# A change to a kernel

A Trainium2 kernel in Tile. Each change is traced through the code before it is run; then its result is given, and at the end why.

## The inputs

From the reference program:

~~~python
D_MODEL = 1024
BATCH = 1
SEQ = 2048
DEPTH = 1
N_META = 16
MIX_WIDTH = D_MODEL
POOL_WIDTH = MIX_WIDTH // 2
POOL_WINDOWS = (2, 4, 8, 16)
POOL_GROUPS = len(POOL_WINDOWS)
POOL_GROUP_DIM = POOL_WIDTH // POOL_GROUPS
ATTN_WIDTH = MIX_WIDTH - POOL_WIDTH
N_HEADS = 4
V_DIM = ATTN_WIDTH // N_HEADS
QK_DIM = V_DIM // 2
QK_COLS = N_HEADS * 2 * QK_DIM
IN_COLS = POOL_WIDTH + 2 * QK_COLS + ATTN_WIDTH
D_FF = 2816
CONV_WIDTH = 3
Q_BLOCK = 128
EPS = 1e-6
kernel_name = "hymba_pool_diffattn_convglu"
_drawn_inputs = setup_inputs
def setup_inputs(seed: int = 0) -> dict:
    key = jax.random.key(seed)
    ks = jax.random.split(key, 20)
    f32 = jnp.float32
    nrm = lambda k, shape, s: (jax.random.normal(k, shape, f32) * s)
    Dp = DEPTH
    return {
        "x": nrm(ks[0], (BATCH, SEQ, D_MODEL), 1.0),
        "meta_tokens": nrm(ks[1], (N_META, D_MODEL), 1.0),
        "norm_mix_g": 1.0 + nrm(ks[2], (Dp, D_MODEL), 0.02),
        "w_in": nrm(ks[3], (Dp, D_MODEL, IN_COLS), D_MODEL ** -0.5),
        "w_pool": nrm(ks[4], (Dp, POOL_GROUPS, POOL_GROUP_DIM, POOL_GROUP_DIM), POOL_GROUP_DIM ** -0.5),
        "b_pool": nrm(ks[5], (Dp, POOL_GROUPS, POOL_GROUP_DIM), 0.02),
        "pool_scale": 1.0 + nrm(ks[6], (Dp, POOL_WIDTH), 0.05),
        "q_norm_g": 1.0 + nrm(ks[7], (Dp, QK_DIM), 0.02),
        "k_norm_g": 1.0 + nrm(ks[8], (Dp, QK_DIM), 0.02),
        "lambda_q1": nrm(ks[9], (Dp, QK_DIM), 0.1),
        "lambda_k1": nrm(ks[10], (Dp, QK_DIM), 0.1),
        "lambda_q2": nrm(ks[11], (Dp, QK_DIM), 0.1),
        "lambda_k2": nrm(ks[12], (Dp, QK_DIM), 0.1),
        "subln_g": 1.0 + nrm(ks[13], (Dp, V_DIM), 0.02),
        "w_out": nrm(ks[14], (Dp, MIX_WIDTH, D_MODEL), MIX_WIDTH ** -0.5),
        "norm_ffn_g": 1.0 + nrm(ks[15], (Dp, D_MODEL), 0.02),
        "w_up": nrm(ks[16], (Dp, D_MODEL, 2 * D_FF), D_MODEL ** -0.5),
        "conv_w": nrm(ks[17], (Dp, CONV_WIDTH, 2 * D_FF), 0.3) + jnp.array([0.0, 0.0, 1.0], f32)[None, :, None],
        "conv_b": nrm(ks[18], (Dp, 2 * D_FF), 0.02),
        "w_down": nrm(ks[19], (Dp, D_FF, D_MODEL), D_FF ** -0.5),
    }
def setup_inputs(seed=0):
    import zlib
    import numpy as np
    out = dict(_drawn_inputs(seed))
    spreads = {}
    factors = {'b_pool': 4.328,
     'q_norm_g': 5.251,
     'k_norm_g': 5.686,
     'lambda_q1': 7.69,
     'lambda_k1': 8.0,
     'subln_g': 5.651,
     'norm_ffn_g': 3.887,
     'conv_b': 4.372,
     'pool_scale': 4.313,
     'lambda_q2': 8.0,
     'lambda_k2': 8.0}
    for name, (base, spread) in spreads.items():
        noise = np.random.default_rng([zlib.crc32(name.encode()), seed]).standard_normal(out[name].shape)
        drawn = base * np.exp(spread * noise) if base else spread * noise
        out[name] = __import__('jax').numpy.asarray(drawn.astype(out[name].dtype))
    for name, factor in factors.items():
        out[name] = (out[name] * factor).astype(out[name].dtype)
    return out
~~~

## The kernel

This version passes the check below. Parts that the changes do not touch are left out, as marked.

~~~python
from contextlib import ExitStack
import concourse.bass as bass
import concourse.tile as tile
from concourse import mybir
from concourse.masks import make_identity
from concourse._compat import with_exitstack
F32 = mybir.dt.float32
F32R = mybir.dt.float32r
BF16 = mybir.dt.bfloat16
AF = mybir.ActivationFunctionType
ALU = mybir.AluOpType
AX = mybir.AxisListType
PSUM = bass.MemoryType.PSUM
P = 128
D = 1024
KC = D // P
NX = 2048
NM = 16
L = NX + NM
NB = NX // P
H = 4
DH = 64
FF = 2816
NF = FF // P
EPS = 1e-6
WINDOWS = (2, 4, 8, 16)
LAM_INIT = 0.2
NEG = -1.0e30
P1_BUFS = 16
P2_BUFS = 7
NT_BUFS = 2
QNP = True
QNV = 1
QNG = 0
PRI_W = 5000
MV = 3
WSP = (0, 1)
USP = (1, 2)
HB = 3
PRI_O = 5000
OPOOL = True
QPM = False
SPM = False
QN_BUFS = 3
PRI_E = 5000
PRI_L = 5000
AT_BUFS = 4
PV_LAG = 3
RAW_BUFS = 2
PS_BUFS = 3
TR_BUFS = 2
PM_BUFS = 2
PO_BUFS = 1
SUB_LAG = 5
SUB1 = 3
SUB2 = 3
QS = (2, 4, 7)
MIXLAG = True
MIXGAP = 2
SPOOL = (1, 1)
SQ_BUFS = 1
VOFF = 0.5
AHEAD = 0.35
PSH = 0.7
SCW = 0.85e-3
VLW = 0.848
OFF = (0.0, 0.0, 0.1, 0.25)
LEN = (0.95, 0.85, 0.75, 0.85)
GAM = (1.0, 1.0, 1.0, 1.05)
GROUPS = (0, 1, 2, 3)
# ... lines 71 to 76 left out
):
# ... lines 78 to 81 left out
    NP = NB // 2
    WP = [2 * P + (NM if n == 0 else 0) for n in range(NP)]
    nT_d = {b: tc.dram_tile([P, 2, KC, NM if b < 0 else P], F32, name=f"nT_d{b + 1}") for b in range(-1, NB)}
    qk_d = [[tc.dram_tile([P, 2, 2, WP[n]], F32, name=f"qk_d{h}_{n}") for n in range(NP)] for h in range(H)]
    v_d = [tc.dram_tile([L, P], F32, name=f"v_d{h}") for h in range(H)]
    mix_d = [tc.dram_tile([2, 2, 4, P, WP[n]], F32, name=f"mix_d{n}") for n in range(NP)]
    def pair_cols(b):
        c0 = 0 if b < 0 else (b % 2) * P + (NM if b < 2 else 0)
        return max(b, 0) // 2, slice(c0, c0 + (NM if b < 0 else P))
# ... lines 91 to 93 left out
    const = ctx.enter_context(tc.tile_pool(name="const", bufs=1))
    ident = const.tile([P, P], F32, name="ident")
    make_identity(nc, ident)
    ident_bf = const.tile([P, P], BF16, name="ident_bf")
    nc.vector.tensor_copy(ident_bf, ident)
    mask_f = const.tile([P, P], F32, name="mask_f")
# ... lines 100 to 104 left out
    mask_bf = const.tile([P, P], BF16, name="mask_bf")
    nc.vector.tensor_copy(mask_bf, mask_f)
    ones_m = const.tile([P, P], F32, name="ones_m")
    nc.vector.memset(ones_m, 1.0 / P)
    eps_t = const.tile([P, 1], F32, name="eps_t")
    nc.vector.memset(eps_t, EPS)
    grow = const.tile([P, P], F32, name="grow")
    sub_g = const.tile([P, 1], F32, name="sub_g")
    bp = const.tile([P, 4], F32, name="bp")
    psc = const.tile([P, 4], F32, name="psc")
    lams = const.tile([P, 2], F32, name="lams")
    lamrow = const.tile([P, 2], F32, name="lamrow")
    s8v = const.tile([NM, 2 * H, NM], F32, name="s8v")
    def load_gains():
        for c in range(2):
            nc.sync.dma_start(grow[:, c * DH:(c + 1) * DH], (q_norm_g, k_norm_g)[c][0].partition_broadcast(P))
        nc.vector.scalar_tensor_tensor(
            grow[:, 0:DH], grow[:, 0:DH], DH ** -0.5, grow[:, DH:P], ALU.mult, ALU.mult)
        nc.vector.tensor_copy(grow[:, DH:P], grow[:, 0:DH])
    def load_consts(pool):
        lamv = pool.tile([P, 4, DH], F32, name="lamv", bufs=1)
        lamp = pool.tile([P, 2, DH], F32, name="lamp", bufs=1)
        nc.sync.dma_start(sub_g, subln_g.rearrange("o d -> d o"))
        nc.vector.tensor_scalar(sub_g, sub_g, 1.0 - LAM_INIT, None, ALU.mult)
        nc.sync.dma_start(bp, b_pool[0].rearrange("g p -> p g"))
        nc.sync.dma_start(psc, pool_scale[0].rearrange("(g p) -> p g", p=P))
        for i, t in enumerate((lq1, lk1, lq2, lk2)):
            nc.sync.dma_start(lamv[:, i, :], t[0].partition_broadcast(P))
        nc.vector.tensor_tensor(lamp, lamv[:, 0::2, :], lamv[:, 1::2, :], ALU.mult)
        nc.vector.tensor_reduce(lams, lamp, AX.X, ALU.add)
        nc.scalar.activation(lams, lams, AF.Exp)
        nc.vector.memset(lamrow[:, 0:1], 1.0)
        nc.vector.tensor_tensor(lamrow[:, 1:2], lams[:, 1:2], lams[:, 0:1], ALU.subtract)
        nc.vector.tensor_scalar(lamrow[:, 1:2], lamrow[:, 1:2], LAM_INIT, None, ALU.subtract)
    def rsqrt_start(pool, ms, shape, tag):
        rows = ms.shape[0]
        ln = pool.tile(shape, F32, name=f"{tag}_ln")[:rows]
        y = pool.tile(shape, F32, name=f"{tag}_y")[:rows]
        nc.scalar.activation(ln, ms, AF.Ln)
        nc.scalar.activation(y, ln, AF.Exp, scale=-0.5)
        return y
    def rsqrt_finish(pool, ms, y, shape, tag):
        rows = ms.shape[0]
        t = pool.tile(shape, F32, name=f"{tag}_t")[:rows]
        r = pool.tile(shape, F32, name=f"{tag}_r")[:rows]
        nc.vector.scalar_tensor_tensor(t, y, -0.5, y, ALU.mult, ALU.mult)
        nc.vector.tensor_tensor(t, t, ms, ALU.mult)
        nc.vector.scalar_tensor_tensor(r, t, 1.5, y, ALU.add, ALU.mult)
        return r
    def rsqrt_small(pool, ms, shape, tag):
        return rsqrt_finish(pool, ms, rsqrt_start(pool, ms, shape, tag), shape, tag)
    def rms_rows(pool, h, T, tag, junk):
        ss = pool.tile([P, 1], F32, name=f"{tag}_ss")[:T]
        nc.scalar.activation(junk, h, AF.Square, accum_out=ss)
        nc.vector.tensor_scalar(ss, ss, 1.0 / D, EPS, ALU.mult, ALU.add)
        return rsqrt_small(pool, ss, [P, 1], tag)
    def split(src, hi, lo, eng=nc.vector):
        nc.scalar.copy(hi, src)
        eng.tensor_tensor(lo, src, hi.bitcast(F32), ALU.subtract)
    def transpose_split(ps_pool, n, T, hi, lo):
        for half in range(2):
            pt = ps_pool.tile([P, 4, P], F32, name="pt")
            for j in range(4):
                kc = half * 4 + j
                nc.tensor.transpose(pt[:, j, :T], n[:T, kc * P:(kc + 1) * P], ident[:T, :T])
            split(pt[:, :, :T], hi[:, half * 4:half * 4 + 4, :T], lo[:, half * 4:half * 4 + 4, :T])
    def mm3(ps, pairs):
        n = len(pairs)
        for i, (a_hi, a_lo, b_hi, b_lo) in enumerate(pairs):
            nc.tensor.matmul(ps, a_hi, b_hi, start=(i == 0), stop=False)
            nc.tensor.matmul(ps, a_hi, b_lo, start=False, stop=False)
            nc.tensor.matmul(ps, a_lo, b_hi, start=False, stop=(i == n - 1))
    LEFT = dict(side="left", reuse_waits="tile")
    RIGHT = dict(side="right", reuse_waits="tile")
    kv = [tc.alloc_tile_pool(name="kv0", bufs=1, **RIGHT), None]
    wip = tc.alloc_tile_pool(name="wip", bufs=1, **RIGHT)
    inp = tc.alloc_tile_pool(name="inp", bufs=2, **RIGHT)
    sml = ctx.enter_context(tc.tile_pool(name="sml", bufs=3, **LEFT))
    qsp = tc.alloc_tile_pool(name="qsp", bufs=2, **LEFT)
    def load_w(h, raws=None):
        whi, wlo = [], []
        src = w_in[0, :, 512:2048].rearrange("k (a c) -> k a c", a=3)[:, :, h * P:(h + 1) * P]
        for kc in range(KC):
            if raws is not None:
                raw = raws[kc]
            else:
                raw = wip.tile([P, 3 * P], F32, name="wraw", bufs=RAW_BUFS)
            hi = wip.tile([P, 3 * P], F32R, name=f"whi{kc}")
            lo = wip.tile([P, 3 * P], F32R, name=f"wlo{kc}")
# ... lines 194 to 197 left out
        return whi, wlo
    def block(b):
        return (NM, 0) if b < 0 else (P, NM + b * P)
    pairs = {}
    def load_x(b):
        T, pos = block(b)
        h = nrm.tile([P, D], F32, name="h", bufs=HB)
        nc.sync.dma_start(h[:T], meta if b < 0 else x2[b * P:(b + 1) * P, :])
        return h
    def norm_block(b, ptr, g_row, h=None):
        T, pos = block(b)
        h = load_x(b) if h is None else h
        n = nrm.tile([P, D], F32, name="n")
        r = rms_rows(nrm, h[:T], T, "n1", n[:T])
        nc.vector.scalar_tensor_tensor(n[:T], h[:T], r, g_row[:T], ALU.mult, ALU.mult)
        pn, pc = pair_cols(b)
        if pn not in pairs:
            pairs[pn] = (nrm if pn % 2 else npa).tile([P, 2, KC, NM + 2 * P], F32R, name="nT", bufs=1)
        nT = pairs[pn][:, :, :, pc]
        transpose_split(ptr, n, T, nT[:, 0], nT[:, 1])
        nc.sync.dma_start(
            nT_d[b].rearrange("p a k t -> p (a k) t"),
            nT.rearrange("p a k t -> p (a k) t").bitcast(F32))
        return nT
    def qkv_block(h, b, nT, whi, wlo, ppm):
        T, pos = block(b)
        ps = ppm.tile([P, 512], F32, name="pm")
        mm3(ps[:T, :3 * P], [(nT[:, 0, kc, :T], nT[:, 1, kc, :T], whi[kc], wlo[kc]) for kc in range(KC)])
        with tc.high_priority(offset=PRI_E):
            qn = inp.tile([P, 2 * P], F32, name="qn", bufs=QN_BUFS)
            nc.scalar.copy(qn[:T], ps[:T, :2 * P])
            vt = inp.tile([P, P], F32, name="vt")
            nc.scalar.copy(vt[:T], ps[:T, 2 * P:3 * P])
            nc.sync.dma_start(v_d[h][pos:pos + T], vt[:T])
            sq = inp.tile([P, 2 * P], F32, name="sq", bufs=SQ_BUFS)
            nc.scalar.activation(sq[:T], qn[:T], AF.Square)
            ss = sml.tile([P, 4], F32, name="ssq")[:T]
        st = {}
        def sums():
            nc.vector.tensor_reduce(ss, sq[:T].rearrange("p (a d) -> p a d", d=DH), AX.X, ALU.add)
            nc.vector.tensor_scalar(ss, ss, 1.0 / DH, EPS, ALU.mult, ALU.add)
            st["y"] = rsqrt_start(sml, ss, [P, 4], "qk")
        def norm():
            r2 = rsqrt_finish(sml, ss, st["y"], [P, 4], "qk")
            (nc.gpsimd if QNP and h and b < NB - QNV else nc.vector).tensor_tensor(
                qn[:T].rearrange("p (a d) -> p a d", d=DH),
                qn[:T].rearrange("p (a d) -> p a d", d=DH),
                r2.unsqueeze(2).broadcast_to([T, 4, DH]),
                ALU.mult,
            )
            (nc.gpsimd if b < NB - QNG else nc.vector).tensor_tensor(qn[:T, 0:P], qn[:T, 0:P], grow[:T], ALU.mult)
        return qn, sums, norm
    def qk_store(h, b, qn, ps_pool, tag):
        T, pos = block(b)
        pt = ps_pool.tile([P, 4, P], F32, name=tag)
        qT = inp.tile([P, 2, 2, P], F32R, name="qT")
        for g in range(2):
            nc.tensor.transpose(pt[:, g, :T], qn[:T, g * P:(g + 1) * P], ident[:T, :T])
        split(pt[:, 0:2, :T], qT[:, :, 0, :T], qT[:, :, 1, :T])
        pn, pc = pair_cols(b)
        nc.sync.dma_start(
            qk_d[h][pn][:, :, :, pc].rearrange("p s a t -> p (s a) t"),
            qT[:, :, :, :T].rearrange("p s a t -> p (s a) t").bitcast(F32),
        )
    def alloc_kv(h):
        pool = kv[h % 2]
        ks = pool.tile([P, 2, L], F32R, name=f"ks{h % 2}")
        if h % 2:
            vs = pool.tile([P, NB * P], F32, name="vs1")
        else:
            vs = pool.tile([P, 4 * D], F32, name="vs0")[:, :NB * P]
        vs = vs.rearrange("p (b e) -> p b e", e=P)
        vm = pool.tile([NM, P], F32, name=f"vm{h % 2}")
        return ks, vs, vm
    def load_kv(h, part, tiles):
        ks, vs, vm = tiles
        t0, t1 = (0 if part == 0 else NM + part * 512), NM + (part + 1) * 512
        for n in (2 * part, 2 * part + 1):
            c0 = 0 if n == 0 else NM + n * 2 * P
            for a in range(2):
                nc.sync.dma_start(
                    ks[a * DH:(a + 1) * DH, :, c0:c0 + WP[n]].bitcast(F32),
                    qk_d[h][n][:, 1, a].rearrange("(c d) t -> d c t", c=2),
                )
        if part == 0:
            nc.sync.dma_start(vm, v_d[h][0:NM])
        nc.sync.dma_start(
            vs[:, 4 * part:4 * part + 4],
            v_d[h][NM + part * 512:t1].rearrange("(b p) e -> p b e", p=P))
    class Mixer:
        def __init__(self, pool, groups, width, eng, raws):
# ... lines 289 to 292 left out
            for kc in range(KC):
                raw = raws[kc]
                nc.sync.dma_start(raw, w_in[0, kc * P:(kc + 1) * P, g0 * P:(g0 + n) * P])
                hi = pool.tile([P, n * P], F32R, name=f"uhi{kc}", bufs=1)
                lo = pool.tile([P, n * P], F32R, name=f"ulo{kc}", bufs=1)
# ... lines 298 to 300 left out
            praw = pool.tile([P, n * P], F32, name="uraw", bufs=1).rearrange("p (g d) -> p g d", d=P)
            nc.sync.dma_start(praw, w_pool[0, g0:g0 + n].rearrange("g c d -> c g d"))
            self.phi = pool.tile([P, n, P], F32R, name="phi", bufs=1)
            self.plo = pool.tile([P, n, P], F32R, name="plo", bufs=1)
            split(praw, self.phi, self.plo)
            self.cnt = pool.tile([P, n, NM], F32, name="cnt", bufs=1)
# ... lines 307 to 310 left out
        def next_tile(self, prev, end):
            uT = self.pool.tile([P, self.G, self.width], F32, name="uT")
            if prev is None:
                nc.gpsimd.memset(uT[:, :, 0:NM], 0.0)
            else:
                nc.gpsimd.tensor_copy(uT[:, :, 0:NM], prev[:, :, end - NM:end])
            return uT
        def pool_block(self, pair, i, uT, ppm):
# ... lines 319 to 324 left out
            while step < w:
                s2 = self.pool.tile([P, self.width], F32, name="ps")
# ... lines 327 to 331 left out
            d = self.pool.tile([P, self.width], F32, name="pd", bufs=1)
# ... lines 333 to 337 left out
            dhl = self.pool.tile([P, 2, self.width], F32R, name="pdhl")
# ... lines 339 to 341 left out
            ps = ppm.tile([P, 512], F32, name="pm")[:, :n]
            mm3(ps, [(self.phi[:, i], self.plo[:, i], dhl[:, 0, NM:end], dhl[:, 1, NM:end])])
            y = self.pool.tile([P, self.width], F32, name="py")[:, :n]
            nc.vector.tensor_scalar(y, ps, bp[:, g:g + 1], psc[:, g:g + 1], ALU.add, ALU.mult)
            yh = self.pool.tile([P, 2, self.width], F32R, name="pyh")[:, :, :n]
# ... lines 347 to 350 left out
    npa = tc.alloc_tile_pool(name="npa", bufs=1, **RIGHT)
    upl = tc.alloc_tile_pool(name="upl", bufs=2, **RIGHT)
    nrm = tc.alloc_tile_pool(name="nrm", bufs=2, **RIGHT)
    GT = 2 * P
    with tc.tile_pool(name="apm", bufs=4, space=PSUM, reuse_waits="tile") as ppm, \
            tc.tile_pool(name="aptr", bufs=4, space=PSUM, reuse_waits="tile") as ptr:
        g_row = nrm.tile([P, D], F32, name="g_row", bufs=1)
# ... lines 358 to 360 left out
        nTs = [norm_block(-1, ptr, g_row, hs[0])]
        wraws = kv[0].tile([P, 4 * D], F32, name="vs0")
        uraws = kv[0].tile([P, 2, L], F32, name="ks0").rearrange("p c t -> p (c t)")
        wcur = load_w(0, [wraws[:, i * 3 * P:(i + 1) * 3 * P] for i in range(KC)])
# ... lines 365 to 369 left out
        NA = len(GROUPS)
        kv0 = alloc_kv(0)
        last = None
        uT = None
        todo = []
        def advance(n):
            for t in todo[:n]:
                for _ in t:
                    pass
            del todo[:n]
        def u_groups(pair, gs):
            nonlocal uT
            W = WP[pair]
            if 0 in gs:
                uT = mixer.next_tile(uT, NM + GT + (NM if pair == 1 else 0))
            for g in gs:
                ps = ppm.tile([P, 512], F32, name="pm")[:, :W]
                cs = slice(g * P, (g + 1) * P)
                mm3(ps, [
                    (mixer.whi[kc][:, cs], mixer.wlo[kc][:, cs],
                     pairs[pair][:, 0, kc, :W], pairs[pair][:, 1, kc, :W]) for kc in range(KC)])
                nc.scalar.copy(uT[:, g, NM:NM + W], ps)
                if todo:
                    advance(1)
            for g in gs:
                todo.append(mixer.pool_block(pair, g, uT, ppm))
        for b in range(-1, NB):
# ... lines 397 to 400 left out
            qn, sums, norm = qkv_block(0, b, nT, *wcur, ppm)
            sums()
            norm()
            if 0 < b < NB - 1:
                u_groups((b - 1) // 2, (0, 1) if b % 2 else (2, 3))
            if b + 2 < NB:
# ... lines 407 to 411 left out
            if last is not None:
                qk_store(0, *last, ptr, "pt")
            if b % 4 == 0 and b > 0:
                load_kv(0, b // 4 - 1, kv0)
            last = (b, qn)
# ... lines 417 to 419 left out
        wcur = load_w(1)
# ... lines 421 to 425 left out
    ntp = tc.alloc_tile_pool(name="ntp", bufs=NT_BUFS, **RIGHT)
    ap = tc.alloc_tile_pool(name="ap", bufs=2, **LEFT)
    kv[1] = tc.alloc_tile_pool(name="kv1", bufs=1, **LEFT)
    ptr = tc.alloc_tile_pool(name="aptr2", bufs=TR_BUFS, space=PSUM, reuse_waits="tile")
    ppm = tc.alloc_tile_pool(name="apm2", bufs=PM_BUFS, space=PSUM, reuse_waits="tile")
    pps = tc.alloc_tile_pool(name="aps", bufs=PS_BUFS, space=PSUM, reuse_waits="tile")
    ppo = tc.alloc_tile_pool(name="apo", bufs=PO_BUFS, space=PSUM, reuse_waits="tile")
    QP = 2 * P
    later = []
    ticks = 0
    def run_later(now):
        with tc.high_priority(offset=PRI_L):
            while later and later[0][0] <= now:
                later.pop(0)[1]()
    def after(lag, fn):
        i = len(later)
        while i > 0 and later[i - 1][0] > ticks + lag:
            i -= 1
        item = (ticks + lag, fn)
        later.insert(i, item)
        return item
    def force(items):
        for item in items:
            if item in later:
                later.remove(item)
                item[1]()
    subs = []
    def subln(o_ps, N, stores):
        o = ap.tile([P, QP], F32, name="o")[:, :N]
        nc.scalar.copy(o, o_ps)
        sq = ap.tile([P, QP], F32, name="osq")[:, :N]
        nc.scalar.activation(sq, o, AF.Square)
        after(SUB_LAG, lambda: subln_rest(o, sq, N, stores))
    def subln_rest(o, sq, N, stores):
        while subs:
            force((subs.pop(0),))
        ms = (ppm.tile([P, 512], F32, name="pm") if SPM else ptr.tile([P, 512], F32, name="pt"))[:, :N]
        nc.tensor.matmul(ms, ones_m, sq, start=True, stop=True)
        y = ap.tile([P, QP], F32, name="oy", bufs=1)[:, :N]
        t = sq
        nc.scalar.activation(y, ms, AF.Ln, bias=eps_t)
        nc.scalar.activation(y, y, AF.Exp, scale=-0.5)
        nc.gpsimd.tensor_tensor(t, y, y, ALU.mult)
        msb = ap.tile([P, QP], F32, name="oms", bufs=1)[:, :N]
        nc.scalar.copy(msb, ms)
        def second():
            nc.vector.scalar_tensor_tensor(t, msb, EPS, t, ALU.add, ALU.mult)
            nc.gpsimd.tensor_scalar(t, t, -0.5, 1.5, ALU.mult, ALU.add)
            nc.gpsimd.tensor_tensor(y, y, t, ALU.mult)
            subs.append(after(SUB2, third))
            if not SUB2:
                force(subs)
        def third():
            nc.vector.scalar_tensor_tensor(o, o, sub_g, y, ALU.mult, ALU.mult)
            oh = ap.tile([P, 2, QP], F32R, name="oh")
            nc.scalar.copy(oh[:, 0, :N], o)
            nc.gpsimd.tensor_tensor(oh[:, 1, :N], o, oh[:, 0, :N].bitcast(F32), ALU.subtract)
            for dst, sl in stores:
                nc.sync.dma_start(dst, oh[:, :, sl].bitcast(F32))
# ... lines 485 to 487 left out
    def load_q(h, n):
        qs = qsp.tile([P, 4 * WP[0]], F32R, name="qs")[:, :4 * WP[n]]
        for r in range(2):
            nc.sync.dma_start(
                qs[r * DH:(r + 1) * DH].rearrange("p (c x) -> p c x", c=2).bitcast(F32),
                qk_d[h][n][:, 0].rearrange("(c d) a t -> d c (a t)", c=2),
            )
        return qs.rearrange("p (c a t) -> p c a t", c=2, a=2)
    def meta_scores(h, qs, ks):
        ps = pps.tile([P, 512], F32, name="s_ps")[:NM, :2 * NM]
        for c in range(2):
            for a in range(2):
                nc.tensor.matmul(
                    ps[:, c * NM:(c + 1) * NM], qs[:, c, a, 0:NM], ks[:, c, 0:NM],
                    start=(a == 0), stop=(a == 1))
        nc.vector.tensor_tensor(
            s8v[:, 2 * h:2 * h + 2], ps.rearrange("p (c t) -> p c t", c=2),
            mask_f[:NM, 0:NM].unsqueeze(1).broadcast_to([NM, 2, NM]), ALU.add)
    mixes = []
    live = [0, 0]
    def stage(key, nm, ls, pt, npc):
        st = {}
        def first():
            mn = sml.tile([P, 2], F32, name="mn")
            nc.vector.tensor_reduce(mn, nm, AX.X, ALU.min)
            fac = sml.tile([P, 2, 5], F32, name="fac")[:, :, :npc]
            nc.vector.tensor_tensor(
                fac, mn.unsqueeze(2).broadcast_to([P, 2, npc]), nm, ALU.subtract)
            nc.scalar.activation(fac, fac, AF.Exp)
            st["fac"] = fac
        def second():
            rr = sml.tile([P, 2], F32, name="rr")
            if npc == 1:
                nc.vector.reciprocal(rr, ls[:, :, 0])
                nc.vector.tensor_tensor(rr, rr, lamrow, ALU.mult)
                st["fac"] = rr.unsqueeze(2)
            else:
                fac = st["fac"]
                nc.vector.tensor_tensor(ls, fac, ls, ALU.mult)
                nc.vector.tensor_reduce(rr, ls, AX.X, ALU.add)
                nc.vector.reciprocal(rr, rr)
                nc.vector.tensor_tensor(rr, rr, lamrow, ALU.mult)
                nc.vector.tensor_tensor(fac, fac, rr.unsqueeze(2).broadcast_to([P, 2, npc]), ALU.mult)
        def scale(ch):
            a1, fac = pt[0][ch], st["fac"]
            if ch % SPOOL[1] < SPOOL[0]:
                nc.gpsimd.tensor_scalar(a1, a1, fac[:, 0, ch:ch + 1], None, ALU.mult)
            else:
                nc.scalar.activation(a1, a1, AF.Copy, scale=fac[:, 0, ch:ch + 1])
        def mix(ch):
            a1, fac = pt[0][ch], st["fac"]
            nc.vector.scalar_tensor_tensor(
                a1, pt[1][ch], fac[:, 1, ch:ch + 1], a1, ALU.mult, ALU.add)
            live[1] -= 1
        def step(ch):
            if ch < npc:
                scale(ch)
            if ch >= MIXGAP:
                mix(ch - MIXGAP)
        if npc > 1:
            first()
        mixes.append((key, second))
        for ch in range(npc + MIXGAP):
            mixes.append((key, lambda ch=ch: step(ch)))
        while not MIXLAG and mixes:
            mix_next()
    def cuts_of(i):
        npc = -(-(8 * (i + 1) + 1) // 32)
        inner = [NM + P * ((i + 1) * a // npc) for a in range(1, npc + 1)]
        while inner[0] > 512:
            inner[0] -= P
        return [0] + inner
    def mix_next():
        mixes.pop(0)[1]()
    def scores(key, qs, n, ks, res):
        q0 = NM if n == 0 else 0
        for ib in range(2):
            i = n * 2 + ib
            U = 1 + 8 * (i + 1)
            npc = -(-U // 32)
            cuts = cuts_of(i)
            nm = sml.tile([P, 2, 5], F32, name="nm")[:, :, :npc]
            ls = sml.tile([P, 2, 5], F32, name="ls")[:, :, :npc]
            pt = [[], []]
            for c in range(2):
                for ch in range(npc):
                    k0, k1 = cuts[ch:ch + 2]
                    s_ps = pps.tile([P, 512], F32, name="s_ps")
                    src = s_ps[:, :k1 - k0]
                    diag = ch == npc - 1
                    while c == 1 and live[1] >= P2_BUFS:
                        mix_next()
                    live[c] += 1
                    dst = ap.tile([P, 512], F32, name=f"p{c + 1}", bufs=P1_BUFS if c == 0 else P2_BUFS)[:, :k1 - k0]
                    pt[c].append(dst)
                    for a in range(2):
                        nc.tensor.matmul(
                            src, qs[:, c, a, q0 + ib * P:q0 + (ib + 1) * P], ks[:, c, k0:k1],
                            start=(a == 0), stop=(a == 1 and not diag))
                    if diag:
                        nc.tensor.matmul(
                            s_ps[:, k1 - k0 - P:k1 - k0], ident_bf, mask_bf, start=False, stop=True)
                    nc.vector.tensor_reduce(nm[:, c, ch:ch + 1], src, AX.X, ALU.max, negate=True)
                    nc.scalar.activation(
                        dst, src, AF.Exp, bias=nm[:, c, ch:ch + 1],
                        accum_out=ls[:, c, ch:ch + 1])
                    if mixes:
                        mix_next()
                    yield SCW * (k1 - k0)
            stage(key, nm, ls, pt, npc)
            res.append((cuts, pt[0]))
    def piece(row, k):
        cuts, tiles = row
        ch = max(c for c in range(len(tiles)) if cuts[c] <= k)
        return tiles[ch][:, k - cuts[ch]:k - cuts[ch] + P]
    def values(key, n, a, vs, vm):
# ... lines 604 to 607 left out
        o_ps = ppo.tile([P, 512], F32, name="o_ps")[:, :QP]
        def pv(v, at, q0, first, last):
            nc.tensor.matmul(o_ps[:, q0:], v, at, start=first, stop=last)
        pt = ptr.tile([P, 512], F32, name="pt")
        for ib in range(2):
            nc.tensor.transpose(pt[:NM, ib * P:(ib + 1) * P], a[ib][1][0][:, 0:NM], ident)
        atm = ap.tile([P, 512], F32, name="at", bufs=AT_BUFS)[:NM, :QP]
        nc.scalar.copy(atm, pt[:NM, :QP])
        pv(vm, atm, 0, True, False)
        late = []
        def products(m, at):
            for jj in range(2):
                j = 2 * m + jj
                q0 = 0 if m < n or jj == 0 else P
                sl = slice(jj * QP, (jj + 1) * QP - q0)
                pv(vs[:, j], at[:, sl], q0, False, m == n and jj == 1)
        for m in range(n + 1):
            pt = ptr.tile([P, 512], F32, name="pt")
# ... lines 626 to 634 left out
            at = ap.tile([P, 512], F32, name="at", bufs=AT_BUFS)
# ... lines 636 to 650 left out
    SC = [SCW * sum(2 * (NM + P * (2 * n + ib + 1)) for ib in range(2)) for n in range(NP)]
    VL = [VLW * (n + 1) for n in range(NP)]
    HEAD = sum(SC) + sum(VL)
# ... lines 654 to 693 left out
    def project(h):
        nonlocal wcur
        whi, wlo = wcur
        stages = []
        def finish(b, qn):
            qk_store(h, b, qn, *((ppm, "pm") if QPM else (ptr, "pt")))
            if b > 0 and b % 4 == 3:
                part = b // 4
                if part == 0:
                    assert ended[0] >= (h - 1) * NP, (h, ended)
                    kvs[h] = alloc_kv(h)
                load_kv(h, part, kvs[h])
                parts.add((h, part))
        for b in range(-1, NB):
            yield h - 1 + OFF[h - 1] + ((b + 1) / (NB + 1)) ** GAM[h - 1] * LEN[h - 1]
            T, pos = block(b)
            nT = ntp.tile([P, 2, KC, P], F32R, name="nTs")[:, :, :, :T]
# ... lines 711 to 713 left out
            force(stages)
            qn, sums, norm = qkv_block(h, b, nT, whi, wlo, ppm)
            stages = [after(QS[0], sums), after(QS[1], norm), after(QS[2], lambda b=b, qn=qn: finish(b, qn))]
# ... lines 717 to 720 left out
    def meta_values(work, vmv):
# ... lines 722 to 738 left out
        pt = ptr.tile([P, 512], F32, name="pt")
# ... lines 740 to 742 left out
        om_ps = ptr.tile([P, 512], F32, name="pt")
# ... lines 744 to 749 left out
    def out_weights(kc):
        with tc.high_priority(offset=PRI_O):
            raw = osp.tile([P, D], F32, name="xt", bufs=3)
            nc.sync.dma_start(raw, w_out[0, kc * P:(kc + 1) * P, :])
            for c in range(0, D, 512):
                cs = slice(c, c + 512)
                split(raw[:, cs], ohi[kc][:, cs], olo[kc][:, cs], nc.gpsimd if OPOOL else nc.vector)
    def out_half(b, k0, base):
        T, pos = block(b)
        mt = osp.tile([P, 2, 4, P], F32R, name="mt")
        pn, pc = pair_cols(b)
# ... lines 761 to 763 left out
        xt = osp.tile([P, D], F32, name="xt", bufs=3)
        nc.sync.dma_start(xt[:T], base)
        for hf in range(2):
            cs = slice(hf * 512, (hf + 1) * 512)
            ps = ppm.tile([P, 512], F32, name="pm")[:T]
# ... lines 769 to 775 left out
    def fill():
# ... lines 777 to 782 left out
        osp = tc.alloc_tile_pool(name="osp", bufs=2, **RIGHT)
        owp = tc.alloc_tile_pool(name="owp", bufs=1, **RIGHT)
        ohi.extend(owp.tile([P, D], F32R, name=f"ohi{kc}") for kc in range(4))
        olo.extend(owp.tile([P, D], F32R, name=f"olo{kc}") for kc in range(4))
        for kc in range(4):
            out_weights(kc)
            yield H - 1
        tail = (kv[0].tile([P, 2 * L], F32R, name="ks0"), kv[0].tile([P, 4 * D], F32R, name="vs0"))
        for t, lst in zip(tail, (ohi, olo)):
            lst.extend(t[:, i * D:(i + 1) * D] for i in range(4))
        for b in range(-1, NB):
# ... lines 794 to 799 left out
            if b == MV:
                meta_values(
                    osp.tile([P, D], F32, name="xt", bufs=3)[:NM],
                    osp.tile([P, D], F32, name="xt", bufs=3)[:NM])
    side = fill()
    target = next(side)
    def step():
        nonlocal target
        target = next(side, 1e9)
    def need(h, part):
        while (h, part) not in parts:
            if later:
                later.pop(0)[1]()
            else:
                step()
# ... lines 815 to 829 left out
    NBK = 3
    TB = 342
    NIN = NBK * TB + 2
    TOK = 1024
    GD = 2
    fnp = tc.alloc_tile_pool(name="fnp", bufs=1, **LEFT)
    uwp = tc.alloc_tile_pool(name="uwp", bufs=2, **LEFT)
    def load_up(ch):
        raw = uwp.tile([P, KC, P], F32, name="uraw")
        nc.sync.dma_start(
            raw, w_up[0, :, ch * P:(ch + 1) * P].rearrange("(k p) f -> p k f", p=P))
        wh = uwp.tile([P, KC, P], F32R, name="uwh")
        wl = uwp.tile([P, KC, P], F32R, name="uwl")
        split(raw, wh, wl)
        return wh, wl
    fnT = [fnp.tile([P, 2, 4, NIN], F32R, name=f"fnT{q}") for q in range(2)]
    def up_products(half, w, pool):
        wh, wl = w
        ps = pool.tile([P, NBK, 512], F32, name="pu")
        nbk, w0 = (NBK, TB) if half == 0 else (2, 512)
        wid = w0 + 2 if half == 0 else w0
        for kc in range(KC):
# ... lines 852 to 858 left out
    with tc.tile_pool(name="os", bufs=2, **LEFT) as sp:
        cw = fnp.tile([P, 4, 2 * NF], F32, name="cw")
        g_row = sp.tile([P, D], F32, name="g2_row", bufs=1)
        nc.sync.dma_start(g_row, norm_ffn_g[0].partition_broadcast(P))
        craw = sp.tile([2 * NF, 4, P], F32, name="craw", bufs=1)
# ... lines 864 to 866 left out
        def out_block(b):
            T, pos = block(b)
            xt = out_half(b, 4, h1_d[pos:pos + T, :])
            if b >= 0:
                nc.sync.dma_start(h2_d[b * P:(b + 1) * P, :], xt)
            n = sp.tile([P, D], F32, name="n2")
            r = rms_rows(sml, xt[:T], T, "n2", n[:T])
            nc.vector.scalar_tensor_tensor(n[:T], xt[:T], r, g_row[:T], ALU.mult, ALU.mult)
            return n
        def out_finish(b, n):
            T, pos = block(b)
            if b >= 7:
                n2T = sp.tile([P, KC, P], F32, name="n2T")
            for q in range(2):
                pt = ptr.tile([P, 512], F32, name="pt").rearrange("p (j t) -> p j t", t=P)
# ... lines 882 to 893 left out
        last = None
        ppx = tc.alloc_tile_pool(name="fpx", bufs=1, space=PSUM, reuse_waits="tile")
        for b in range(-1, NB):
# ... lines 897 to 899 left out
            if b == 4:
                pt = ptr.tile([P, 512], F32, name="pt")
# ... lines 902 to 913 left out
    with tc.tile_pool(name="fc", bufs=1, **RIGHT) as cp, \
            tc.tile_pool(name="fw", bufs=2, **RIGHT) as wp, \
            tc.tile_pool(name="fs", bufs=1, **RIGHT) as sp, \
            tc.tile_pool(name="fg", bufs=3, **RIGHT) as gp, \
            tc.tile_pool(name="fpu", bufs=2, space=PSUM, reuse_waits="tile") as ppu, \
            tc.tile_pool(name="fpd", bufs=2, space=PSUM, reuse_waits="tile") as ppd:
        halo = cp.tile([P, 2 * NF, 2], F32, name="halo")
        for half in range(2):
            if half == 1:
                fnT = [fnp.tile([P, 2, 4, NIN], F32R, name=f"fnT{q}") for q in range(2)]
                c0 = NM + TOK
                for kc in range(KC):
                    for c in range(0, TOK, 512):
                        cs = slice(c, c + 512)
                        raw = cp.tile([P, 512], F32, name="nraw", bufs=2)
                        nc.sync.dma_start(raw, n2_d[kc, :, c0 + c:c0 + c + 512])
                        split(raw, fnT[kc // 4][:, 0, kc % 4, cs], fnT[kc // 4][:, 1, kc % 4, cs])
            acc = [cp.tile([P, D], F32, name=f"acc{b}") for b in range(8)]
            for b in range(8):
                nc.sync.dma_start(acc[b], h2_d[half * TOK + b * P:half * TOK + (b + 1) * P, :])
            def up(j):
                cc = []
                for part in range(2):
# ... lines 937 to 941 left out
                    c = sp.tile([P, NBK * TB], F32, name=f"c{part}", bufs=2)
# ... lines 943 to 963 left out
                g = gp.tile([P, 2, NBK * TB], F32R, name="g")
                g = g.rearrange("p a (b t) -> p a b t", t=TB) if half == 0 else g[:, :, :TOK]
                split(cc[0], g[:, 0], g[:, 1])
                raw = wp.tile([P, D], F32, name="draw")
                nc.sync.dma_start(raw, w_down[0, j * P:(j + 1) * P, :])
                dh = wp.tile([P, D], F32R, name="dwh", bufs=3)
                dl = wp.tile([P, D], F32R, name="dwl", bufs=3)
                split(raw, dh, dl)
                return g.rearrange("p a b t -> p a (b t)") if half == 0 else g, dh, dl
            def down(grp, end=False):
                for b in range(8):
                    t0 = (2 if half == 0 else 0) + b * P
                    tk = slice(t0, t0 + P)
                    wide = ppu.tile([P, NBK, 512], F32, name="pu") if end and b % 2 else None
                    for hf in range(2):
                        cs = slice(hf * 512, (hf + 1) * 512)
                        ps = ppd.tile([P, 512], F32, name="pd") if wide is None else wide[:, hf]
# ... lines 981 to 997 left out
_INS = ['x', 'meta_tokens', 'norm_mix_g', 'w_in', 'w_pool', 'b_pool', 'pool_scale', 'q_norm_g', 'k_norm_g',
        'lambda_q1', 'lambda_k1', 'lambda_q2', 'lambda_k2', 'subln_g', 'w_out', 'norm_ffn_g',
        'w_up', 'conv_w', 'conv_b', 'w_down']
_OUTS = [((1, 2048, 1024), 'float32')]
def kernel(**inputs):
# ... lines 1003 to 1009 left out
    for name in _INS:
        a = _np.ascontiguousarray(inputs[name])
        arrays[f"in_{name}_dram"] = a
        args.append(nc.dram_tensor(f"in_{name}_dram", a.shape, _mybir.dt.from_np(a.dtype), kind="ExternalInput").ap())
    for i, (shape, dtype) in enumerate(_OUTS):
        dt = _mybir.dt.from_np(_np.dtype(dtype))
        args.append(nc.dram_tensor(f"out_{i}_dram", shape, dt, kind="ExternalOutput").ap())
# ... lines 1017 to 1021 left out
~~~

## The check

Each version is built for the chip and then run in the instruction-level simulator with its race detector on. The run must end, and the outputs must be finite and agree with the reference within bounds. A version can fail by a data race, a semaphore race, a deadlock, NaN or inf, wrong values, a read of memory that it has not written, or a refusal by the build. The simulator fills memory that was never written with NaN and refuses most reads of bytes that still belong to an earlier tile. Tile gives a tile its slot at its first write; tiles of one tag take their slots in the order in which the code first writes them, while other ready work may be reordered; a deadlock over slots is found when the kernel is built.

## Change 1, to the kernel above

~~~diff
--- before.py
+++ after.py
@@ -26,8 +26,8 @@
 WINDOWS = (2, 4, 8, 16)
 LAM_INIT = 0.2
 NEG = -1.0e30
-P1_BUFS = 16
-P2_BUFS = 7
+P1_BUFS = 20
+P2_BUFS = 12
 NT_BUFS = 2
 QNP = True
 QNV = 1
@@ -41,7 +41,7 @@
 OPOOL = True
 QPM = False
 SPM = False
-QN_BUFS = 3
+QN_BUFS = 2
 PRI_E = 5000
 PRI_L = 5000
 AT_BUFS = 4
@@ -219,45 +219,47 @@
             nT_d[b].rearrange("p a k t -> p (a k) t"),
             nT.rearrange("p a k t -> p (a k) t").bitcast(F32))
         return nT
-    def qkv_block(h, b, nT, whi, wlo, ppm):
-        T, pos = block(b)
-        ps = ppm.tile([P, 512], F32, name="pm")
-        mm3(ps[:T, :3 * P], [(nT[:, 0, kc, :T], nT[:, 1, kc, :T], whi[kc], wlo[kc]) for kc in range(KC)])
-        with tc.high_priority(offset=PRI_E):
-            qn = inp.tile([P, 2 * P], F32, name="qn", bufs=QN_BUFS)
-            nc.scalar.copy(qn[:T], ps[:T, :2 * P])
-            vt = inp.tile([P, P], F32, name="vt")
-            nc.scalar.copy(vt[:T], ps[:T, 2 * P:3 * P])
-            nc.sync.dma_start(v_d[h][pos:pos + T], vt[:T])
-            sq = inp.tile([P, 2 * P], F32, name="sq", bufs=SQ_BUFS)
-            nc.scalar.activation(sq[:T], qn[:T], AF.Square)
-            ss = sml.tile([P, 4], F32, name="ssq")[:T]
+    def qkv_blocks(h, bs, nTs, whi, wlo, ppm):
+        T, n = block(bs[0])[0], len(bs)
+        qn = inp.tile([P, 2, 2 * P], F32, name="qn", bufs=QN_BUFS)[:T, :n]
+        sq = inp.tile([P, 2, 2 * P], F32, name="sq", bufs=SQ_BUFS)[:T, :n]
+        ss = sml.tile([P, 8], F32, name="ssq")[:T, :4 * n]
+        def products(i):
+            b, nT = bs[i], nTs[i]
+            pos = block(b)[1]
+            ps = ppm.tile([P, 512], F32, name="pm")
+            mm3(ps[:T, :3 * P], [(nT[:, 0, kc, :T], nT[:, 1, kc, :T], whi[kc], wlo[kc]) for kc in range(KC)])
+            with tc.high_priority(offset=PRI_E):
+                nc.scalar.copy(qn[:, i], ps[:T, :2 * P])
+                vt = inp.tile([P, P], F32, name="vt")
+                nc.scalar.copy(vt[:T], ps[:T, 2 * P:3 * P])
+                nc.sync.dma_start(v_d[h][pos:pos + T], vt[:T])
         st = {}
         def sums():
-            nc.vector.tensor_reduce(ss, sq[:T].rearrange("p (a d) -> p a d", d=DH), AX.X, ALU.add)
+            nc.scalar.activation(sq, qn, AF.Square)
+            nc.vector.tensor_reduce(ss, sq.rearrange("p n (a d) -> p (n a) d", d=DH), AX.X, ALU.add)
             nc.vector.tensor_scalar(ss, ss, 1.0 / DH, EPS, ALU.mult, ALU.add)
-            st["y"] = rsqrt_start(sml, ss, [P, 4], "qk")
+            st["y"] = rsqrt_start(sml, ss, [P, 4 * n], f"qk{n}")
         def norm():
-            r2 = rsqrt_finish(sml, ss, st["y"], [P, 4], "qk")
-            (nc.gpsimd if QNP and h and b < NB - QNV else nc.vector).tensor_tensor(
-                qn[:T].rearrange("p (a d) -> p a d", d=DH),
-                qn[:T].rearrange("p (a d) -> p a d", d=DH),
-                r2.unsqueeze(2).broadcast_to([T, 4, DH]),
-                ALU.mult,
-            )
-            (nc.gpsimd if b < NB - QNG else nc.vector).tensor_tensor(qn[:T, 0:P], qn[:T, 0:P], grow[:T], ALU.mult)
-        return qn, sums, norm
-    def qk_store(h, b, qn, ps_pool, tag):
-        T, pos = block(b)
-        pt = ps_pool.tile([P, 4, P], F32, name=tag)
-        qT = inp.tile([P, 2, 2, P], F32R, name="qT")
+            r2 = rsqrt_finish(sml, ss, st["y"], [P, 4 * n], f"qk{n}")
+            heads = qn.rearrange("p n (a d) -> p (n a) d", d=DH)
+            (nc.gpsimd if QNP and h and bs[-1] < NB - QNV else nc.vector).tensor_tensor(
+                heads, heads, r2.unsqueeze(2).broadcast_to([T, 4 * n, DH]), ALU.mult)
+            (nc.gpsimd if bs[-1] < NB - QNG else nc.vector).tensor_tensor(
+                qn[:, :, 0:P], qn[:, :, 0:P], grow[:T].unsqueeze(1).broadcast_to([T, n, P]), ALU.mult)
+        return qn, products, sums, norm
+    def qk_store(h, bs, qn, ps_pool, tag):
+        T, n = block(bs[0])[0], len(bs)
+        pt = ps_pool.tile([P, 512], F32, name=tag)[:, :2 * n * T].rearrange("p (g t) -> p g t", g=2)
+        qT = inp.tile([P, 2, 2, 2 * P], F32R, name="qT", bufs=1)[:, :, :, :n * T]
         for g in range(2):
-            nc.tensor.transpose(pt[:, g, :T], qn[:T, g * P:(g + 1) * P], ident[:T, :T])
-        split(pt[:, 0:2, :T], qT[:, :, 0, :T], qT[:, :, 1, :T])
-        pn, pc = pair_cols(b)
+            for i in range(n):
+                nc.tensor.transpose(pt[:, g, i * T:(i + 1) * T], qn[:, i, g * P:(g + 1) * P], ident[:T, :T])
+        split(pt, qT[:, :, 0], qT[:, :, 1])
+        pn, pc = pair_cols(bs[0])
         nc.sync.dma_start(
-            qk_d[h][pn][:, :, :, pc].rearrange("p s a t -> p (s a) t"),
-            qT[:, :, :, :T].rearrange("p s a t -> p (s a) t").bitcast(F32),
+            qk_d[h][pn][:, :, :, pc.start:pc.start + n * T].rearrange("p s a t -> p (s a) t"),
+            qT.rearrange("p s a t -> p (s a) t").bitcast(F32),
         )
     def alloc_kv(h):
         pool = kv[h % 2]
@@ -398,9 +400,19 @@
             if b == NB - 1:
                 u_groups(NP - 1, (0, 1))
                 u_groups(NP - 1, (2, 3))
-            qn, sums, norm = qkv_block(0, b, nT, *wcur, ppm)
-            sums()
-            norm()
+            if b < 0 or b % 2 == 0:
+                if b >= 0:
+                    qk_store(0, *last, ptr, "pt")
+                bs = (b,) if b < 0 else (b, b + 1)
+                held = [nT]
+                qn, products, sums, norm = qkv_blocks(0, bs, held, *wcur, ppm)
+            else:
+                held.append(nT)
+            products(b - bs[0])
+            if b == bs[-1]:
+                sums()
+                norm()
+                last = (bs, qn)
             if 0 < b < NB - 1:
                 u_groups((b - 1) // 2, (0, 1) if b % 2 else (2, 3))
             if b + 2 < NB:
@@ -409,11 +421,8 @@
                 nTs.append(norm_block(b + 2, ptr, g_row, hs[b + 3]))
             if b == 0:
                 load_consts(upl)
-            if last is not None:
-                qk_store(0, *last, ptr, "pt")
             if b % 4 == 0 and b > 0:
                 load_kv(0, b // 4 - 1, kv0)
-            last = (b, qn)
         advance(2)
         qk_store(0, *last, ptr, "pt")
         load_kv(0, 3, kv0)
@@ -505,52 +514,54 @@
             mask_f[:NM, 0:NM].unsqueeze(1).broadcast_to([NM, 2, NM]), ALU.add)
     mixes = []
     live = [0, 0]
-    def stage(key, nm, ls, pt, npc):
+    def stage(key, nm, ls, pts, npcs):
+        npc = npcs[1]
         st = {}
         def first():
-            mn = sml.tile([P, 2], F32, name="mn")
+            mn = sml.tile([P, 4], F32, name="mn")
             nc.vector.tensor_reduce(mn, nm, AX.X, ALU.min)
-            fac = sml.tile([P, 2, 5], F32, name="fac")[:, :, :npc]
+            fac = sml.tile([P, 4, 5], F32, name="fac")[:, :, :npc]
             nc.vector.tensor_tensor(
-                fac, mn.unsqueeze(2).broadcast_to([P, 2, npc]), nm, ALU.subtract)
+                fac, mn.unsqueeze(2).broadcast_to([P, 4, npc]), nm, ALU.subtract)
             nc.scalar.activation(fac, fac, AF.Exp)
             st["fac"] = fac
         def second():
-            rr = sml.tile([P, 2], F32, name="rr")
+            rr = sml.tile([P, 4], F32, name="rr")
+            by_map = rr.rearrange("p (b c) -> p b c", c=2)
+            lam = lamrow.unsqueeze(1).broadcast_to([P, 2, 2])
             if npc == 1:
                 nc.vector.reciprocal(rr, ls[:, :, 0])
-                nc.vector.tensor_tensor(rr, rr, lamrow, ALU.mult)
+                nc.vector.tensor_tensor(by_map, by_map, lam, ALU.mult)
                 st["fac"] = rr.unsqueeze(2)
             else:
                 fac = st["fac"]
                 nc.vector.tensor_tensor(ls, fac, ls, ALU.mult)
                 nc.vector.tensor_reduce(rr, ls, AX.X, ALU.add)
                 nc.vector.reciprocal(rr, rr)
-                nc.vector.tensor_tensor(rr, rr, lamrow, ALU.mult)
-                nc.vector.tensor_tensor(fac, fac, rr.unsqueeze(2).broadcast_to([P, 2, npc]), ALU.mult)
-        def scale(ch):
-            a1, fac = pt[0][ch], st["fac"]
+                nc.vector.tensor_tensor(by_map, by_map, lam, ALU.mult)
+                nc.vector.tensor_tensor(fac, fac, rr.unsqueeze(2).broadcast_to([P, 4, npc]), ALU.mult)
+        order = [(ib, ch) for ib in range(2) for ch in range(npcs[ib])]
+        def scale(ib, ch):
+            a1, fac = pts[ib][0][ch], st["fac"]
             if ch % SPOOL[1] < SPOOL[0]:
-                nc.gpsimd.tensor_scalar(a1, a1, fac[:, 0, ch:ch + 1], None, ALU.mult)
+                nc.gpsimd.tensor_scalar(a1, a1, fac[:, 2 * ib, ch:ch + 1], None, ALU.mult)
             else:
-                nc.scalar.activation(a1, a1, AF.Copy, scale=fac[:, 0, ch:ch + 1])
-        def mix(ch):
-            a1, fac = pt[0][ch], st["fac"]
+                nc.scalar.activation(a1, a1, AF.Copy, scale=fac[:, 2 * ib, ch:ch + 1])
+        def mix(ib, ch):
+            a1, fac = pts[ib][0][ch], st["fac"]
             nc.vector.scalar_tensor_tensor(
-                a1, pt[1][ch], fac[:, 1, ch:ch + 1], a1, ALU.mult, ALU.add)
+                a1, pts[ib][1][ch], fac[:, 2 * ib + 1, ch:ch + 1], a1, ALU.mult, ALU.add)
             live[1] -= 1
-        def step(ch):
-            if ch < npc:
-                scale(ch)
-            if ch >= MIXGAP:
-                mix(ch - MIXGAP)
+        def step(i):
+            if i < len(order):
+                scale(*order[i])
+            if i >= MIXGAP:
+                mix(*order[i - MIXGAP])
         if npc > 1:
             first()
         mixes.append((key, second))
-        for ch in range(npc + MIXGAP):
-            mixes.append((key, lambda ch=ch: step(ch)))
-        while not MIXLAG and mixes:
-            mix_next()
+        for i in range(len(order) + MIXGAP):
+            mixes.append((key, lambda i=i: step(i)))
     def cuts_of(i):
         npc = -(-(8 * (i + 1) + 1) // 32)
         inner = [NM + P * ((i + 1) * a // npc) for a in range(1, npc + 1)]
@@ -561,20 +572,24 @@
         mixes.pop(0)[1]()
     def scores(key, qs, n, ks, res):
         q0 = NM if n == 0 else 0
+        npcs = [len(cuts_of(2 * n + ib)) - 1 for ib in range(2)]
+        npc = npcs[1]
+        nm = sml.tile([P, 4, 5], F32, name="nm")[:, :, :npc]
+        ls = sml.tile([P, 4, 5], F32, name="ls")[:, :, :npc]
+        if npcs[0] < npc:
+            nc.gpsimd.memset(nm[:, 0:2, npcs[0]:], -NEG)
+            nc.gpsimd.memset(ls[:, 0:2, npcs[0]:], 0.0)
+        pts = []
         for ib in range(2):
             i = n * 2 + ib
-            U = 1 + 8 * (i + 1)
-            npc = -(-U // 32)
             cuts = cuts_of(i)
-            nm = sml.tile([P, 2, 5], F32, name="nm")[:, :, :npc]
-            ls = sml.tile([P, 2, 5], F32, name="ls")[:, :, :npc]
             pt = [[], []]
             for c in range(2):
-                for ch in range(npc):
+                for ch in range(npcs[ib]):
                     k0, k1 = cuts[ch:ch + 2]
                     s_ps = pps.tile([P, 512], F32, name="s_ps")
                     src = s_ps[:, :k1 - k0]
-                    diag = ch == npc - 1
+                    diag = ch == npcs[ib] - 1
                     while c == 1 and live[1] >= P2_BUFS:
                         mix_next()
                     live[c] += 1
@@ -587,15 +602,17 @@
                     if diag:
                         nc.tensor.matmul(
                             s_ps[:, k1 - k0 - P:k1 - k0], ident_bf, mask_bf, start=False, stop=True)
-                    nc.vector.tensor_reduce(nm[:, c, ch:ch + 1], src, AX.X, ALU.max, negate=True)
+                    col = 2 * ib + c
+                    nc.vector.tensor_reduce(nm[:, col, ch:ch + 1], src, AX.X, ALU.max, negate=True)
                     nc.scalar.activation(
-                        dst, src, AF.Exp, bias=nm[:, c, ch:ch + 1],
-                        accum_out=ls[:, c, ch:ch + 1])
+                        dst, src, AF.Exp, bias=nm[:, col, ch:ch + 1],
+                        accum_out=ls[:, col, ch:ch + 1])
                     if mixes:
                         mix_next()
                     yield SCW * (k1 - k0)
-            stage(key, nm, ls, pt, npc)
+            pts.append(pt)
             res.append((cuts, pt[0]))
+        stage(key, nm, ls, pts, npcs)
     def piece(row, k):
         cuts, tiles = row
         ch = max(c for c in range(len(tiles)) if cuts[c] <= k)
@@ -695,10 +712,10 @@
         nonlocal wcur
         whi, wlo = wcur
         stages = []
-        def finish(b, qn):
-            qk_store(h, b, qn, *((ppm, "pm") if QPM else (ptr, "pt")))
-            if b > 0 and b % 4 == 3:
-                part = b // 4
+        def finish(bs, qn):
+            qk_store(h, bs, qn, *((ppm, "pm") if QPM else (ptr, "pt")))
+            if bs[-1] > 0 and bs[-1] % 4 == 3:
+                part = bs[-1] // 4
                 if part == 0:
                     assert ended[0] >= (h - 1) * NP, (h, ended)
                     kvs[h] = alloc_kv(h)
@@ -711,9 +728,17 @@
             nc.sync.dma_start(
                 nT.rearrange("p a k t -> p (a k) t").bitcast(F32),
                 nT_d[b].rearrange("p a k t -> p (a k) t"))
-            force(stages)
-            qn, sums, norm = qkv_block(h, b, nT, whi, wlo, ppm)
-            stages = [after(QS[0], sums), after(QS[1], norm), after(QS[2], lambda b=b, qn=qn: finish(b, qn))]
+            if b < 0 or b % 2 == 0:
+                force(stages)
+                bs = (b,) if b < 0 else (b, b + 1)
+                held = [nT]
+                qn, products, sums, norm = qkv_blocks(h, bs, held, whi, wlo, ppm)
+            else:
+                held.append(nT)
+            products(b - bs[0])
+            if b == bs[-1]:
+                stages = [after(QS[0], sums), after(QS[1], norm),
+                          after(QS[2], lambda bs=bs, qn=qn: finish(bs, qn))]
         run_later(1 << 30)
         if h + 1 < H:
             with tc.high_priority(offset=PRI_W):
~~~

### Trace

1. The hunks in diff order:
 - `P1_BUFS` 16→20 and `P2_BUFS` 7→12: `ap` tags p1 and p2.
 - `QN_BUFS` 3→2: `inp` tag qn.
 - `qkv_block`→`qkv_blocks`: qn and sq become [P,2,256], ssq becomes [P,8], rsqrt tags become `qk1_*` and `qk2_*`, and Square moves into `sums`.
 - `qk_store`: one `pt` bank for two blocks, qT [P,2,2,256] with bufs=1, and one DMA into `qk_d`.
 - Phase A loop: store, products and sums per pair.
 - `stage`: four columns, both row blocks together, `order` over (ib, ch).
 - `scores`: nm and ls are [P,4,5], two gpsimd memsets pad them, and `stage` is called once per pair.
 - `project` and `finish`: pairs in place of blocks.

2. Is there space in the attention phase? Bytes per partition, small tiles rounded up to 32:
 - const: five 512 B tiles, two of 256 B, six small = 3264.
 - kv0: 16512+16384+512 = 33408. kv1: 16512+8192+512 = 25216.
 - wip: 2·1536+16·1536 = 27648.
 - inp: qn 4096, vt 1024, sq 2048, qT 4096 = 11264.
 - sml: ssq and eight qk tags 864, mn and rr 192, nm, ls and fac 864, five n2 tags 480 = 2400.
 - qsp: 2·4352 = 8704. ntp: 2·8192 = 16384.
 - ap: p1 40960, p2 24576, o 2048, osq 2048, oy 1024, oms 1024, oh 4096, at 8192 = 83968.
 
 The total is 212256. The Trainium skill's SBUF page gives 224 KiB less 16 KiB of descriptor scratch, about 208 KiB = 212992. That leaves about 600 bytes. It fits, provided the left-out lines allocate no further tile.

3. Phase A space: const 3264, kv0 33408, wip 27648, inp 11264, sml 2400, qsp 8704, npa 17408. nrm is h 12288, n 8192, g_row 4096, nT 17408, n1 tags 320 = 42304. upl at width 288 (unseen, taken as 16+272) is uhi/ulo 32768, uraw/phi/plo 6144, cnt 256, uT 9216, ps 2304, pd 1152, pdhl 4608, py 2304, pyh 4608, lamv/lamp 1536 = 64896. The total is 211296, below 212992 by 1696. This sum rests on that width.

4. The fill phase swaps wip, inp and ntp (55296) for osp and owp (53248), so it is smaller than step 2. Later phases gain only the sml growth of 672 bytes.

5. `qkv_blocks` shapes. Meta: T=16, n=1, qn [16,1,256], ss [16,4]. Pair: qn [128,2,256], ss [128,8]. The view "p n (a d) -> p (n a) d" has strides 256 for n and 64 for a with a=4, so it merges into one step of 64. r2 is [T,4n], matching `broadcast_to([T, 4 * n, DH])`. grow becomes [T,n,128] against qn[:, :, 0:P]. GpSimd touches only SBUF here.

6. Is qn fully written before Square? `products(0)` copies qn[:,0] and `products(1)` copies qn[:,1]; `sums` is called or queued only under `if b == bs[-1]`. `held` gains the second nT before `products(1)` indexes it. Both halves have writers.

7. `qk_store`. Pair: pt is 512 fp32, exactly one 2 KiB bank, viewed as [P,2,256]. The four transposes write columns 0:128, 128:256, 256:384 and 384:512. Meta uses 32 columns as 2×16. All columns read by `split` are written. DRAM side: meta at columns 0:16; (0,1) has `pc.start`=16, giving 16:272, and WP[0]=272; (2,3) gives 0:256; (14,15) gives 0:256 of WP[7]=256. Sizes match, and s and a merge on both sides.

8. Is K stored before it is loaded in phase A? At b=4 `qk_store` stores (2,3) first, then `load_kv(0, 0, kv0)` runs; it reads qk_d pairs 0 and 1. At b=8 pair (6,7) is stored before part 1, and b=12 is alike. After the loop (14,15) is stored, then part 3 loaded. The order holds for every part.

9. `project`: with pair (2,3), `bs[-1] % 4 == 3` fires part 0; (6,7), (10,11) and (14,15) fire the others. `force(stages)` at each even b runs the previous pair's finish before the new qn is written, so two qn slots, one sq and one qT cannot form a cycle. The last pair is flushed by `run_later(1 << 30)`. Lags 2, 4, 7 keep sums, norm and finish in order, also when `need` pops the head of `later`.

10. Score columns. n=0: npcs (1,1). n=1: i=2 has U=25, one piece; i=3 has U=33, two. n=7: U=121 gives 4, U=129 gives 5. For unequal pairs the memsets cover nm[:,0:2,npcs[0]:] and ls likewise, and the reduces write columns 2ib+c. Every element read by `first` is written.

11. Does padding bring in inf or wrong values? `-NEG` is 1e30, so min ignores it; fac = mn − 1e30 is finite, exp gives 0, ls pad is 0, and the product is 0. Row 0's sum is unchanged. For npc=1 `ls[:, :, 0]` has four written columns. `lam` repeats (1, −λ) over b, matching col = 2ib + c, and `scale`/`mix` read columns 2ib and 2ib+1.

12. Can `mix_next` pop an empty list? In pair 7 the current pair holds at most 8 live p2 tiles before the ninth. Reaching 12 needs at least four from an older pair, and those decrements are still in `mixes`. The loop ends with an entry available. Each p2 slot's last reader is therefore emitted before its reuse.

13. Step order: n=7 gives 9 scale/mix entries plus MIXGAP, i=0..10. `scale` i runs two steps before its `mix`, the last mix at i=10. All nine p1 tiles are mixed.

14. p1 slots: adjacent pairs hold at most 8+9=17, within 20. `attention`, `all_scores` and the head of `values` are left out, so how far scores run ahead is unseen. The printed code still calls `stage` after the last piece's yield with no further yield between, so an exhausted generator has queued its mixes as before.

15. sml rotation with bufs=3: after pair 7 queues 12 mixes, pair 0 (4 pieces) pops 4 and adds 5, leaving 13; pair 1 (6 pieces) pops 6, leaving 7 and adding 6. The 8 left over from pair 7 are gone during pair 2's first pops. fac of pair 2 is allocated at that pair's end, so at most three are held and reuse comes after the last read.

16. No fault was found. The riskiest point is SBUF space, closed by the sum in step 2 with only about 600 bytes spare; next is the padded nm and ls read, closed by the two memsets. A build refusal over space is the leading alternative, then a slot cycle through unseen scheduling lines. The forecast is a pass.

Verdict before the run: it passes the check (chance of passing: 84 in 100).

### Result

The version passed the check.

## Why change 1 passed

A near version was refused by the build:

~~~text
ValueError: Not enough space for pool "nrm" with 41.3125 kb per partition, max_allocated=0 in MemoryType.SB. There was 36.8125 kb per partition left
  Pool allocated at kernel.py:355
  line 1043, in kernel: layer_kernel(tc, *args)
~~~

From that version to this one:

~~~diff
--- before.py
+++ after.py
@@ -42,5 +42,5 @@
 QPM = False
 SPM = False
-QN_BUFS = 3
+QN_BUFS = 2
 PRI_E = 5000
 PRI_L = 5000
@@ -252,5 +252,5 @@
         T, n = block(bs[0])[0], len(bs)
         pt = ps_pool.tile([P, 512], F32, name=tag)[:, :2 * n * T].rearrange("p (g t) -> p g t", g=2)
-        qT = inp.tile([P, 2, 2, 2 * P], F32R, name="qT")[:, :, :, :n * T]
+        qT = inp.tile([P, 2, 2, 2 * P], F32R, name="qT", bufs=1)[:, :, :, :n * T]
         for g in range(2):
             for i in range(n):
~~~

Space in SBUF is the place where the change could most easily have broken. Pairing blocks doubles qn to 2048 B, sq to 2048 B and qT to 4096 B per buffer, so `QN_BUFS = 2` and `bufs=1` on qT hold `inp` at 4096 + 1024 + 2048 + 4096 = 11264 B. The near version had three qn slots and two qT slots, 6144 B more. Its message says "nrm" needs 41.3125 kb with 36.8125 kb left, 4.5 kb short. Returning 6 kb leaves 42.8125 kb, so `nrm` fits with 1.5 kb spare. The deciding rule, that a pool must fit in what is left, comes from the message.

The single qT slot is safe because its last reader is the store DMA and the next `qk_store` comes a pair later. Two qn slots suffice because `force(stages)`, or in the first phase `qk_store(0, *last, ptr, "pt")`, emits the previous pair's readers before the next qn is written.

The padded columns are closed by the memsets of `nm` to `-NEG` and `ls` to 0.0: exp gives a factor of 0 and the sum is unchanged.

On a chip. No chip run of this version is shown, and a pass in the simulator leaves that open.

The trace in hindsight. The forecast was right. Steps 2 and 3, the byte sums, decided it. Step 3 is false in "below 212992 by 1696": the message gives 36.8125 + 6 − 41.3125 = 1.5 kb, or 1536 B. Its 42304 B for `nrm` is exact. The sum rested on a guessed `upl` width and left-out lines. Step 2's total of 212256 B recounts correctly from printed tiles, but left-out tiles were not excluded; the pass settles that the phase fits. Steps 14 and 15 rested on the unseen order and lead of scores; the pass settles that no slot cycle arises in the build. Steps 5 to 13 recount correctly.

To carry over. When a change widens tiles to cover two blocks, add up every phase's pools in bytes with the new buffer counts, including the earlier phase that shares the widened pool, and check that each reduced slot's last reader is emitted before its next write.
